# A change to a kernel

A Trainium2 kernel in raw Bass. Each change is traced through the code before it is run; then its result is given, and at the end why.

## The inputs

From the reference program:

~~~python
D_MODEL = 1024
BATCH = 1
SEQ = 512
DEPTH = 1
CHUNK = 64
Q_BLOCK = 128
HEAD_DIM = 64
H_FOX = 8
H_CHK = 8
W_FOX = H_FOX * HEAD_DIM
W_CHK = H_CHK * HEAD_DIM
LEFT_CHUNKS = 8
MAX_REL = 128
N_REL = 2 * MAX_REL + 1
N_BRANCH = 2
D_FF = 4 * D_MODEL
EPS = 1e-6
NEG = -1e30
N_IN = 3 * W_FOX + H_FOX + 3 * W_CHK + N_BRANCH * D_MODEL
SPLITS = tuple(np.cumsum([W_FOX, W_FOX, W_FOX, H_FOX, W_CHK, W_CHK, W_CHK]).tolist())
DEPTH_2 = 2
N_EVEN = (DEPTH_2 + 1) // 2
N_ODD = DEPTH_2 // 2
DN_ALPHA = (2.0 * DEPTH_2) ** 0.25
DN_BETA = (8.0 * DEPTH_2) ** -0.25
LN_EPS = 1e-5
RMS_EPS = 1e-6
GLA_HEADS = 4
GLA_DK = 64
GLA_DV = 128
GLA_GATE_RANK = 16
GLA_TAU = 16.0
GLA_QK = GLA_HEADS * GLA_DK
GLA_V = GLA_HEADS * GLA_DV
GLA_SPLITS = (GLA_QK, GLA_QK, GLA_V, GLA_V, GLA_GATE_RANK)
GLA_IN = sum(GLA_SPLITS)
GLA_OFFSETS = tuple(int(o) for o in np.cumsum(GLA_SPLITS)[:-1])
RW_HEADS = 8
RW_N = 64
RW_W = RW_HEADS * RW_N
RW_DECAY_RANK = 64
RW_A_RANK = 64
RW_GATE_RANK = 160
def setup_inputs(seed=0):
    out = dict(first_inputs(seed))
    for name, value in second_inputs(seed + 1).items():
        if name != "x":
            out[name + "_2"] = value
    return out
def setup_inputs(seed=0):
    import zlib
    import numpy as np
    out = dict(_drawn_inputs(seed))
    spreads = {}
    factors = {'norm1': 7.732,
     'norm2': 3.188,
     'gla_gate_b_2': 7.721,
     'gla_norm_g_2': 8.0,
     'rwkv_w2_2': 2.979,
     'rwkv_a0_2': 8.0,
     'rwkv_k_k_2': 8.0,
     'rwkv_k_a_2': 8.0,
     'rwkv_r_k_2': 3.261,
     'rwkv_ln_g_2': 8.0,
     'rwkv_ln_b_2': 8.0,
     'mla_q_norm_g_2': 8.0,
     'mla_w_q_b_2': 3.131,
     'mla_kv_norm_g_2': 8.0}
    for name, (base, spread) in spreads.items():
        noise = np.random.default_rng([zlib.crc32(name.encode()), seed]).standard_normal(out[name].shape)
        drawn = base * np.exp(spread * noise) if base else spread * noise
        out[name] = __import__('jax').numpy.asarray(drawn.astype(out[name].dtype))
    for name, factor in factors.items():
        out[name] = (out[name] * factor).astype(out[name].dtype)
    return out
~~~

## The kernel

This version passes the check below. Parts that the changes do not touch are left out, as marked.

~~~python
import math
from contextlib import ExitStack
import numpy as np
import concourse.bass as bass
from concourse import mybir
F32 = mybir.dt.float32
F32R = mybir.dt.float32r
BF16 = mybir.dt.bfloat16
I32 = mybir.dt.int32
ACT = mybir.ActivationFunctionType
ALU = mybir.AluOpType
AX = mybir.AxisListType
P = 128
T = 512
D = 1024
KD = D // P
NT = T // P
# ... lines 18 to 22 left out
RNCH = T // RC
# ... lines 24 to 27 left out
DN_ALPHA = 4.0 ** 0.25
# ... lines 29 to 32 left out
    def __init__(self, sem):
        self.sem, self.base = sem, 0
    def at(self, n):
        return self.sem, n + self.base
class Chain:
    def __init__(self, eng, signal, before=0):
        self.eng, self.counter, self.before, self.n = eng, signal, before, 0
# ... lines 40 to 44 left out
    def __init__(self, nc, ctx):
        self.nc, self.ctx, self.counters, self.stage_no, self.named = nc, ctx, {}, 0, 0
    def sb(self, ctx, name, shape, dtype=F32, side="left"):
# ... lines 48 to 55 left out
    def sig(self, name):
        if name not in self.counters:
            self.counters[name] = Signal(self.ctx.enter_context(self.nc.semaphore(name)))
        return self.counters[name]
# ... lines 60 to 72 left out
    nc, ctx = core.nc, core.ctx
    core.x = core.sb(ctx, "x", [P, KD, T])
    core.ident = core.sb(ctx, "ident", [P, P])
    core.ones = core.sb(ctx, "ones", [P, 32])
    core.mean_ones = core.sb(ctx, "mean_ones", [P, P])
    core.head_ones = core.sb(ctx, "head_ones", [P, P])
    core.centre = core.sb(ctx, "centre", [P, P])
    core.head_ident = core.sb(ctx, "head_ident", [P, HD])
    core.chunk_mask = core.sb(ctx, "chunk_mask", [P, P], BF16)
    core.tri = core.sb(ctx, "tri", [P, 2, P])
    core.in_chunk = core.sb(ctx, "in_chunk", [P, CPT, HD])
    core.scan_keep = core.sb(ctx, "scan_keep", [P, T])
    core.pick_pair_head = core.sb(ctx, "pick_pair_head", [P, 4, P])
    core.of_own_half = core.sb(ctx, "of_own_half", [P, HD])
# ... lines 87 to 93 left out
    for layer in range(2):
        for half in range(2):
            vectors += [(f"ln_g{layer}{half}", A["ln_g_2"][layer, half]),
                        (f"ln_b{layer}{half}", A["ln_b_2"][layer, half])]
    places, at = [], 0
# ... lines 99 to 104 left out
    core.places, core.row_tiles = places, -(-at // P)
    core.vec = core.sb(ctx, "vec", [P, core.row_tiles * P])
    core.v = {name: core.vec[:, at:at + n] for name, _, at, n in places}
# ... lines 108 to 143 left out
    core.AH = core.sb(ctx, "act_hi", [P, KD, T], F32R)
    core.AL = core.sb(ctx, "act_lo", [P, KD, T], F32R)
class Span:
    def __init__(self, signal, n):
        self.sem, self.before = signal.sem, signal.base
        signal.base += n
    def at(self, n):
        return self.sem, n + self.before
class Load:
    def __init__(self, n, kt, pieces, width, room):
        self.n, self.kt, self.pieces, self.width, self.room = n, kt, pieces, width, room
class Part:
    def __init__(self, weights, g, n, load):
        self.weights, self.g, self.n, self.load = weights, g, n, load
        assert n <= KD * P
# ... lines 159 to 163 left out
    def __init__(self, weights, g, n, pair, which):
        super().__init__(weights, g, n, pair.loads[which in "cd"])
        self.pair, self.which = pair, which
    def raw_there(self):
        w, i = self.weights, self.pair.i
        first, second = (w.landed_at(load) for load in self.pair.loads)
        return {"a": [first], "b": [w.sums.at(4 * i + 2)], "c": [w.sums.at(4 * i + 4)], "d": [second]}[self.which]
    def sources(self):
        S, (_, (_, a22)) = self.pair.seven.S, self.pair.blocks()
        found = {"a": self.weights.raw_of(self.pair.loads[0])[:, 0:2 * T], "b": S[:, 0:2 * T], "c": S[:, 2 * T:4 * T],
                 "d": a22}[self.which]
        return [(slice(0, self.n), found)]
class Pair:
    def __init__(self, weights, i, loads):
        self.weights, self.i, self.loads = weights, i, loads
    def blocks(self):
        return [self.weights.halves_of(load, self.seven) for load in self.loads]
class Weights:
    LOADS = 3
    def __init__(self, core, ctx):
        self.parts, self.loads, self.pairs = [], [], 0
# ... lines 185 to 187 left out
        self.hi, self.lo, self.used = core.sig("w_hi_ready"), core.sig("w_lo_ready"), core.sig("w_used")
        self.sums, self.made = core.sig("w_sums"), core.sig("seven_made")
        self.kept, self.added = core.sig("seven_kept"), core.sig("seven_added")
# ... lines 191 to 195 left out
        load.before, self.users[room] = self.users.get(room), load
        self.loads.append(load)
        return load
    def add(self, kt, tiles, pieces, width=P):
        load = self.add_load(kt, pieces, width, self.singles % self.LOADS)
        self.singles += 1
        part = Part(self, len(self.parts), kt * tiles * width, load)
        load.freed = [self.lo.at(part.g + 1)]
        self.parts.append(part)
        return part
    def add_pair(self, kt, first, second):
        rooms = self.pairs % 2, self.LOADS - self.pairs % 2
        pair = Pair(self, self.pairs, [self.add_load(kt, pieces, P, room) for pieces, room in zip((first, second), rooms)])
        pair.loads[1].pair = pair
        self.pairs += 1
        self.singles = -(-self.singles // self.LOADS) * self.LOADS
        pair.parts = [PairPart(self, len(self.parts) + n, T if which == "d" else 2 * T, pair, which)
                      for n, which in enumerate("abcd")]
        self.parts += pair.parts
        pair.loads[0].freed = [self.sums.at(4 * pair.i + 4), self.lo.at(pair.parts[0].g + 1)]
        pair.loads[1].freed = [self.lo.at(pair.parts[3].g + 1)]
# ... lines 217 to 237 left out
        for k0, kt, at, width, src in load.pieces:
# ... lines 239 to 245 left out
    def loads_before(self, e, n):
        n = min(n, len(self.loads))
        for i in range(self.issued, n):
# ... lines 249 to 254 stand in the diff
    def bind(self, operand, ready, epilogue):
        self.operand, self.ready, self.epilogue = operand, ready, epilogue
    def part(self, u):
        return self.parts[u // self.group]
    def starts(self, u, k):
        return self.part(u) if k == 0 and u % self.group == 0 else None
    def ends(self, u, k):
        last = u % self.group == self.group - 1 or u == self.tiles - 1
# ... lines 263 to 268 stand in the diff
    def __init__(self, weights, name, tiles, kt, pieces):
        self.name, self.tiles, self.kt, self.group = name, tiles, kt, 1
        self.pairs = [weights.add_pair(kt, pieces(u), pieces(u + 1)) for u in range(0, tiles, 2)]
        self.parts = [part for pair in self.pairs for part in pair.parts]
    def bind_seven(self, seven):
        self.seven = seven
        for pair in self.pairs:
            pair.seven = seven
    def starts(self, u, k):
        return None
# ... lines 279 to 282 left out
    def __init__(self, weights, name, kt, pieces):
        self.name, self.tiles, self.kt, self.group, self.parts = name, 1, kt, 1, []
        self.load = weights.add_load(kt, pieces, self.WIDTH, weights.LOADS + 1)
    def keep_weights(self, core, ctx):
        self.load.tile = core.sb(ctx, f"w32_{self.name}", [P, self.kt * self.WIDTH])
    def starts(self, u, k):
        return None
# ... lines 290 to 304 left out
class TokenJob(Job):
    def __init__(self, weights, name, kt, pieces, together=1):
        self.name, self.tiles, self.kt, self.group, self.together = name, NT, kt, NT, together
        self.parts = [weights.add(2, 1, pieces(k), T) for k in range(0, kt, 2)]
    def starts(self, u, k):
        return self.parts[k // 2] if u == 0 and k % 2 == 0 else None
    def ends(self, u, k):
        return self.parts[k // 2] if u == NT - 1 and k % 2 else None
    def factors(self, g, s, k):
        w_hi, w_lo = (w[:, k % 2 * T:k % 2 * T + T] for w in g.split_of(self.parts[k // 2]))
        hi, lo = (x[:, s.u * P:(s.u + 1) * P] for x in self.operand(s, k))
        return (hi, w_hi), (lo, w_hi), (hi, w_lo)
def columns(w, first, kt):
    view = w.rearrange("(k p) n -> p k n", p=P)
    return lambda u: [(0, kt, 0, P, view[:, :, first + u * P:first + u * P + P])]
WHOLE = slice(0, T)
HALVES = (slice(0, T // 2), slice(T // 2, T))
EDGE = 4
class Sub:
    def __init__(self, job, u, cols, group=1):
        self.job, self.u, self.cols, self.group = job, u, cols, group
        self.pair = job.pairs[u // 2] if isinstance(job, SevenJob) else None
        self.starts = [job.starts(u, k) if cols.start == 0 else None for k in range(job.kt)]
        self.ends = [job.ends(u, k) if cols.stop == T else None for k in range(job.kt)]
# ... lines 329 to 335 stand in the diff
        self.late = range(0)
        on_boundary(core, ctx, "w_gap", 512)
        self.w_hi = [core.sb(ctx, f"w_hi{r}", [P, KD * P], F32R) for r in range(self.SLOTS)]
        self.w_lo = [core.sb(ctx, f"w_lo{r}", [P, KD * P], F32R) for r in range(self.SLOTS)]
        self.first, self.end = jobs[0].parts[0].g, jobs[-1].parts[-1].g + 1
        self.subs = []
        tiles = [(j, u) for j in jobs for u in range(j.tiles)]
        starts = {j.name: next(n for n, tile in enumerate(tiles) if tile[0] is j) for j in jobs}
        starts["end"] = len(tiles)
        self.edges = {}
        n = 0
        while n < len(tiles):
            behind = next((name for name in norms if starts[name] == n + self.tail_of(name)), None)
            ahead = next((name for name in norms if starts[name] == n), None)
            if behind or ahead:
                self.edges[behind or ahead, "tail" if behind else "head"] = len(self.subs)
                edge = self.tail_of(behind) if behind else EDGE
                for h in range(2):
                    for i in range(edge):
                        group = 1 if behind else (EDGE, 2)[h] if i == 0 else 0 if i < (EDGE, 2)[h] else 1
                        self.subs.append(Sub(*tiles[n + i], HALVES[h], group))
# ... lines 357 to 373 stand in the diff
                four = [4 * (s.pair.i % 2) + i for i in range(4)]
                s.banks, s.befores = [self.bank[b] for b in four], [before.get(b) for b in four]
# ... lines 376 to 394 left out
            epilogue = s.job.epilogue
# ... lines 396 to 404 left out
        self.made, self.made_act = Span(core.sig("g_made_dve"), made), Span(core.sig("g_made_act"), made_act)
    def tail_of(self, name):
        return self.tails.get(name, EDGE)
    def start_of(self, job):
        return next(s.n for s in self.subs if s.job is job)
    def last_sub(self, job, u):
        return [s for s in self.subs if s.job is job and s.u == u][-1]
    def sub_of(self, job, u, half):
        return next(s for s in self.subs if s.job is job and s.u == u and s.cols in (WHOLE, HALVES[half]))
# ... lines 414 to 440 left out
        parts = self.weights.parts
# ... lines 442 to 447 left out
    def split_high(self, e, part):
        w = self.weights
        for there in part.raw_there():
            e.wait_ge(*there)
        if self.first + self.SLOTS <= part.g < self.end:
            e.wait_ge(*w.used.at(part.g - self.SLOTS + 1))
        for at, src in part.sources():
            last = e.activation(self.split_of(part)[0][:, at], src, ACT.Copy)
        last.then_inc(w.hi.sem, 1)
    def split_low(self, e, part):
        w = self.weights
        e.wait_ge(*w.hi.at(part.g + 1))
        w_hi, w_lo = self.split_of(part)
        for at, src in part.sources():
            last = e.tensor_tensor(w_lo[:, at], src, w_hi[:, at].bitcast(F32), ALU.subtract)
        last.then_inc(w.lo.sem, 1)
    def multiply(self, e, group, between):
        w = self.weights
        kt = group[0].job.kt
        for k in range(kt):
# ... lines 468 to 480 stand in the diff
                    last.then_inc(w.used.sem, 1)
                elif k == kt - 1:
                    last.then_inc(self.partial.sem, 1)
    def run(self, *hooks):
# ... lines 485 to 487 left out
        def _(e):
# ... lines 489 to 494 left out
        def _(e):
# ... lines 496 to 500 left out
        def _(e):
# ... lines 502 to 578 left out
    def scalar(self, e, a, b):
        return
# ... lines 581 to 597 left out
    def __init__(self, core, g, jobs, norm, high_at, low_at, sums_at, made_at, extra, extra_free, splits, free=None,
                 high_free=None):
        self.core, self.g, self.w, self.norm, self.splits, self.free = core, g, core.weights, norm, splits, free
        self.high_free = high_free
        self.subs = [s for s in g.subs if s.job in jobs and s.group]
        name = core.name_of_next
        self.hi, self.lo = (core.alias(name(f"t_{s}"), [P, 4, 4, T // 2], F32R, at) for s, at in
                            (("hi", high_at), ("lo", low_at)))
# ... lines 606 to 609 left out
        self.kept = core.alias(name("kept"), [P, T // 2], F32, made_at + 5 * T * 2)
        self.extra = [core.alias(name("w32"), [P, T], F32, at)[:, :] for at in extra]
        self.extra_free = extra_free
        self.whole, self.made = Span(core.sig("t_whole"), 8), Span(core.sig("t_made"), 16)
# ... lines 614 to 774 left out
    def there(self, g, s):
        return g.dve_of(s)
# ... lines 777 to 780 left out
    def __init__(self, dst, func=None, scale=1.0):
        self.dst, self.func, self.scale = dst, func or ACT.Copy, scale
    def there(self, g, s):
        return g.act_of(s)
    def emptied(self, g, s):
        return g.act_of(s)
    def scalar(self, e, g, s):
        e.wait_ge(*g.finished(s))
        e.activation(self.dst(s.u)[:, s.cols], s.acc, self.func, scale=self.scale).then_inc(g.act.sem, 1)
    def vector(self, e, g, s):
        return
class KeepSum(Epilogue):
    DVE_STEPS = (2, 2)
    def __init__(self, dst, home=0):
        self.dst, self.home = dst, home
    def scalar(self, e, g, s):
        e.wait_ge(*g.finished(s))
        e.activation(self.dst, s.acc[self.home:self.home + NarrowJob.WIDTH, :], ACT.Copy).then_inc(g.act.sem, 1)
# ... lines 799 to 807 left out
    def scalar(self, e, g, s):
        e.wait_ge(*g.finished(s))
        for j in range(2):
            last = e.activation(self.dst(2 * s.u + j)[0:HD, s.cols], s.acc[HD * j:HD * j + HD, :], ACT.Copy,
                                scale=self.scale)
        last.then_inc(g.act.sem, 1)
class KeepShifted(Epilogue):
    def __init__(self, dst, share, shift, first=0, order=(0,)):
        self.dst, self.share, self.shift, self.shifted, self.order = dst, share, shift, shift.shifted, order
        self.rest = shift.rest[:, first:first + share.shape[1]]
    def scalar(self, e, g, s):
        e.wait_ge(*g.finished(s))
        g.dve_through(e, s.n - 2)
        u = self.order[s.u]
        e.activation(self.shifted[:, s.n % 2, 1:T], s.acc[:, 0:T - 1], ACT.Identity, scale=self.share[:, u:u + 1])\
         .then_inc(g.act.sem, 1)
# ... lines 824 to 829 left out
class Shift(Hook):
    def __init__(self, core, ctx, shares, shifted):
        self.shares, self.shifted = shares, shifted
        self.rest = core.sb(ctx, "shift_rest", [P, sum(share.shape[1] for share in shares)])
        self.made = Span(core.sig("shift_made"), 1 + len(shares))
    def wait(self, e):
        e.wait_ge(*self.made.at(1 + len(self.shares)))
    def vector_after(self, e, n):
        if n == self.behind:
            e.memset(self.shifted[:, :, 0:1], 0.0).then_inc(self.made.sem, 1)
            at = 0
            for share in self.shares:
                rest = self.rest[:, at:at + share.shape[1]]
                e.tensor_scalar(rest, share, -1.0, 1.0, ALU.mult, ALU.add).then_inc(self.made.sem, 1)
# ... lines 844 to 855 stand in the diff
         .then_inc(g.dve.sem, 1)
class ReluSquared(Epilogue):
    DVE_STEPS, ACT_STEPS = (1, 1), 1
    def __init__(self, r, y, high, low):
        self.r, self.y, self.high, self.low = r, y, high, low
    def emptied(self, g, s):
        return g.made_act.at(s.made_act)
    def scalar(self, e, g, s):
# ... lines 864 to 866 left out
        e.activation(r, s.acc, ACT.Relu).then_inc(g.made_act.sem, 1)
# ... lines 868 to 880 left out
    def __init__(self, core, tiles, *places):
        super().__init__(*places)
        self.squared, self.placed = Span(core.sig("seven_square"), tiles), Span(core.sig("seven_low"), tiles // 2)
# ... lines 884 to 908 left out
    def __init__(self, gate, y, high, low):
        self.gate, self.y, self.high, self.low = gate, y, high, low
# ... lines 911 to 942 left out
    def __init__(self, core, pairs, *tiles):
        super().__init__(*tiles)
        self.placed = Span(core.sig("seven_low"), pairs)
# ... lines 946 to 971 left out
    def __init__(self, gates, y, high, low, gates_ready):
        self.gates, self.y, self.high, self.low, self.gates_ready = gates, y, high, low, gates_ready
    def emptied(self, g, s):
        return g.made.at(s.made - 1) if s.u % 2 else g.dve_of(s)
    def scalar(self, e, g, s):
        if s.u % 2:
            e.wait_ge(*g.made.at(s.made))
            e.activation(self.high(s.u // 2), self.gates[:, s.u // 2, :], ACT.Copy).then_inc(g.act.sem, 1)
# ... lines 980 to 996 left out
    def __init__(self, core, src, high, low, after=(-1,) * KD):
        self.src, self.high, self.low, self.after = src, high, low, after
        self.hi, self.lo = Span(core.sig("lead_hi"), len(after)), Span(core.sig("lead_lo"), len(after))
        self.free = [None] * len(after)
# ... lines 1001 to 1015 left out
    def __init__(self, core, tile, func, after):
        self.tile, self.func, self.after = tile, func, after
        self.done = Span(core.sig("through"), len(after))
# ... lines 1019 to 1025 left out
    def __init__(self, k, cols, h, after, before):
        self.k, self.cols, self.h, self.after, self.before = k, cols, h, after, before
# ... lines 1028 to 1329 left out
def behind(core, gemm, name, before, **kinds):
    tail = gemm.edges[name, "tail"]
# ... lines 1332 to 1338 stand in the diff
def rms_between(core, g, name, before, g_vec, in_place):
    tail, head, a, b, kinds = behind(core, g, name, before, g=g_vec, in_place=in_place, eps=1e-6)
    squares = [Square(k, WHOLE, 0, tail - EDGE + k, tail - EDGE + (k | 3) + 1.5) for k in range(EDGE)]
# ... lines 1342 to 1346 left out
def ln_between(core, g, name, before, layer, half):
    tail, head, a, b, kinds = behind(core, g, name, before, g=core.v[f"ln_g{layer}{half}"],
                                     b=core.v[f"ln_b{layer}{half}"], eps=1e-5)
# ... lines 1350 to 1356 stand in the diff
    EARLY, LATE = (0, 1), (2, 3)
# ... lines 1358 to 1673 left out
    def __init__(self, core, ctx):
        self.core, self.tile = core, core.sb(ctx, "wide_mask", [P, T], BF16)
        self.made = Span(core.sig("wide_mask"), 2)
# ... lines 1677 to 1684 left out
    def __init__(self, core, src, high, low, steps, free):
        self.src, self.high, self.low, self.steps, self.free = src, high, low, steps, free
        self.hi, self.lo = Span(core.sig("split_hi"), KD), Span(core.sig("split_lo"), KD)
# ... lines 1688 to 1718 left out
    def place(self, g, n):
        self.g, self.n = g, n
# ... lines 1721 to 1787 left out
class Rope(Hook):
    STEPS = 12
    def __init__(self, core, ctx, A, scratch_at, first):
# ... lines 1791 to 1799 left out
        self.loaded, self.marked = Span(core.sig("rope_loaded"), 32), Span(core.sig("rope_marked"), 2)
# ... lines 1801 to 1807 stand in the diff
    def add_again(self, x, places):
        self.again = x, places, Span(self.core.sig("rope_again"), 16 * len(places))
# ... lines 1810 to 1813 left out
    def swap(self, e, n):
        x, swapped, there, _, _, _, (swaps, _, _), part = self.tiles[n]
        e.wait_ge(*there)
        for two in range(2):
            e.dma_start(swapped[part.start + two:part.stop:2, :], x[part.start + 1 - two:part.stop:2, :]).then_inc(swaps.sem, 16)
    def place(self, e, n):
        x, _, _, behind, places, _, (_, turned, placed), _ = self.tiles[n]
        e.wait_ge(*turned.at(3 if behind is not None else 3 * NT))
        for rows, dst in places:
            e.dma_start(dst, x[rows, :]).then_inc(placed.sem, 16)
    def turn(self, e, n):
# ... lines 1825 to 1828 left out
        for q in quarters:
            e.tensor_tensor(swapped[:, q], swapped[:, q], self.sine[:, q], ALU.mult).then_inc(turned.sem, 1)
            e.tensor_tensor(x[:, q], x[:, q], self.cosine[:, q], ALU.mult).then_inc(turned.sem, 1)
        e.wait_ge(*turned.at(2 * NT))
        for q in quarters:
            e.tensor_tensor(x[:, q], x[:, q], swapped[:, q], ALU.add).then_inc(turned.sem, 1)
    def load(self, e):
# ... lines 1836 to 1839 left out
        e.affine_select(out=self.parity[:, :], in_=self.parity[:, :], compare_op=ALU.not_equal, fill=-1.0, base=0,
# ... lines 1841 to 1852 stand in the diff
            self.place(e, n)
    def vector_after(self, e, n):
# ... lines 1855 to 1857 left out
        for x, swapped, there, behind, _, scale, (swaps, turned, _), part in self.tiles:
            if n == behind:
                x, swapped = x[part, :], swapped[part, :]
                e.wait_ge(*there)
                e.wait_ge(*self.table.at(2))
                e.wait_ge(*swaps.at(32))
                e.scalar_tensor_tensor(out=swapped, in0=swapped, scalar=scale, in1=self.sine[part, :], op0=ALU.mult,
                                       op1=ALU.mult).then_inc(turned.sem, 1)
                e.scalar_tensor_tensor(out=x, in0=x, scalar=scale, in1=self.cosine[part, :], op0=ALU.mult, op1=ALU.mult)\
                 .then_inc(turned.sem, 1)
                e.wait_ge(*turned.at(2))
                e.tensor_tensor(x, x, swapped, ALU.add).then_inc(turned.sem, 1)
# ... lines 1870 to 1905 left out
    def __init__(self, rope, free):
        self.rope, self.free = rope, free
# ... lines 1908 to 1911 left out
    def __init__(self, rope):
        self.rope = rope
# ... lines 1914 to 1916 left out
    def __init__(self, signal, names):
        self.counter, self.names = signal, list(names)
        self.index = {name: n + 1 for n, name in enumerate(self.names)}
        assert len(self.index) == len(self.names)
        self.marked = 0
# ... lines 1922 to 1925 left out
    def at(self, name, it=0, ahead=0):
        return self.counter.at(it * len(self.names) + (ahead * len(self.names) + self.index[name]))
# ... lines 1928 to 1930 left out
    def __init__(self, signal, names):
        super().__init__(signal, len(names))
        self.index, self.marked = {name: n + 1 for n, name in enumerate(names)}, 0
# ... lines 1934 to 2410 left out
def rwkv_chunks_stage(core, rw, decay, rate, gate, o, o_at, G, F, spare, at):
# ... lines 2412 to 2446 left out
    BANKS, FIRST = 7, 4
# ... lines 2448 to 2854 left out
            def add(p, j, power, old, new, part):
                e.wait_ge(*dve.of(f"X{power // 2}{j}.{p}"))
                dve.mark(tt(new[:, :, 1, :], old[:, :, 1, :], part, ALU.add), f"X{power}{j}.{p}")
# ... lines 2858 to 3251 left out
    def __init__(self, states, alpha):
        super().__init__(states.early, scale=1.0 / alpha)
# ... lines 3254 to 3257 left out
def plan(core, A):
# ... lines 3259 to 3261 left out
    def add(name, tiles, kt, pieces, group=1):
        jobs[name] = Job(w, name, tiles, kt, pieces, group)
# ... lines 3264 to 3296 left out
    odd = A["mla_w_in_2"][0]
    odd_k = odd.rearrange("(k p) n -> p k n", p=P)
    q_b = A["mla_w_q_b_2"][0].rearrange("(k p) (h n) -> p k h n", p=P, h=MLA_H)
# ... lines 3300 to 3306 stand in the diff
                                                            for t in range(2)], group=2)
# ... lines 3308 to 3314 stand in the diff
            if layer and c == len(CHUNKS) - 1:
# ... lines 3316 to 3336 left out
def first_attentions(core, ctx, A, scratch, o, o_at, wide, wide_at):
    J, nc = core.jobs, core.nc
    values_at = nc.sbuf_base
# ... lines 3340 to 3392 left out
def mix_and_ffn(core, ctx, A, o, o_at, wide, wide_at):
# ... lines 3394 to 3406 left out
    def hidden_ready(up):
        def ready(e, s, k):
            if s.n == g.start_of(s.job):
                low = up.epilogue
                e.wait_ge(*(low.low_there(g, g.last_sub(up, k)) if isinstance(low, SevenRelu) else g.dve_of(g.last_sub(up, k))))
        return ready
    def mixed_ready(e, s, k):
        if s.u == 0:
            e.wait_ge(*g.dve_of(g.last_sub(J["branch"], 2 * k + 1)))
# ... lines 3416 to 3419 left out
    for c in range(4):
        tiles = r, y, tile_of(hid_hi), tile_of(hid_lo)
        J[f"up{c}"].bind(act, lambda e, s, k: norm2.wait(e, s, k), SevenRelu(core, KD, *tiles) if c else ReluSquared(*tiles))
# ... lines 3423 to 3429 left out
    J["glr"].bind(lambda s, k: core.x[:, k, :], lambda e, s, k: e.wait_ge(*final.scaled.at(2 * KD)), KeepSum(wide[0:NarrowJob.WIDTH, 15, :]))
# ... lines 3431 to 3443 left out
    there = lambda name, u: g.act_of(g.last_sub(J[name], u))
# ... lines 3445 to 3449 left out
    splits = [g.start_of(J["down0"]) + 2 + k for k in range(4)]
    seven = SevenProducts(core, g, [J[f"up{c}"] for c in range(1, 4)], norm2, wide_at, wide_at + KD * T * 4, o_at, o_at + 4 * T * 4,
                          (o_at + 7 * T * 4, gate_at), [norm2.lo_at(1, KD - 1), norm2.lo_at(1, KD - 2)], splits,
                          free=g.dve_of(g.last_sub(J["branch"], 2 * KD - 1)))
# ... lines 3454 to 3466 stand in the diff
            tiles = r, y, tile_of(hid_hi), tile_of(hid_lo)
            seven = isinstance(J[up], SevenJob)
            J[up].bind(act, lambda e, s, k: self.first_norm.wait(e, s, k),
# ... lines 3470 to 3478 left out
    def x_ready(self, e, s, k):
        if s.u == 0:
            self.first_norm.wait_placed(e)
    def hidden_ready(self, up):
        def ready(e, s, k):
            if s.n == self.g.start_of(s.job):
                low = up.epilogue
                e.wait_ge(*(low.placed.at(k + 1) if isinstance(low, SevenSilu) else self.g.dve_of(self.g.last_sub(up, 2 * k + 1))))
        return ready
    def norms(self, g, behind_ffn):
        J, layer = self.core.jobs, self.layer
# ... lines 3490 to 3493 left out
def even_out_to_end(core, ctx, A, o, o_at, out):
# ... lines 3495 to 3497 left out
    norm_at = core.wide_at + KD * size
# ... lines 3499 to 3501 left out
    hid_hi, hid_lo = (core.sb(ctx, f"hid_{s}", [P, KD, T], F32R) for s in ("hi", "lo"))
# ... lines 3503 to 3509 stand in the diff
    early = lambda u: (first_half, second_half)[u // 4][:, u % 4, :]
    states = States(core, o, wide[:, 0:4, :], decay, wide[:, 8:12, :], wide[:, 4:8, :], gate, wide[:, 12, :],
# ... lines 3512 to 3515 left out
    values_at = core.wide_at
# ... lines 3517 to 3519 left out
                   enumerate(("qr", "swapped")))
# ... lines 3521 to 3527 stand in the diff
        if s.u == 0:
            ffn.second_norm.wait_placed(e)
# ... lines 3530 to 3537 left out
    J["k_pe"].bind(lambda s, k: core.x[:, k, :], lambda e, s, k: ffn.second_norm.wait_placed(e), KeepSum(k_pe[turning, :], HD))
# ... lines 3539 to 3541 left out
    for quad in range(4):
        J[f"kn{quad}"].bind(operand_of(kv_hi, kv_lo), always, KeepHeads(lambda h, quad=quad: ks[:, quad % 2, h, :]))
        J[f"qr{quad}"].bind(act, q_normed, Keep(lambda u, quad=quad: qr[:, quad % 2, :]))
        J[f"qn{quad}"].bind(act, always, KeepHeads(lambda h, quad=quad: qs[:, quad % 2, h, :], scale=scale))
# ... lines 3546 to 3557 stand in the diff
                   level=(head + 6,), root=(head + 9,), scale=(head + 8,), readers=(v0,),
                   ready=lambda k, h: J["kv"].epilogue.there(g, g.sub_of(J["kv"], k, 1)))
    there = [g.last_sub(J["q"], k).n for k in range(6)]
    q_norm = Norm(core, tile_of(o), 6, [Square(k, WHOLE, 0, there[k], there[min(k | 3, 5)] + 1.5) for k in range(6)],
                  tile_of(core.AH), tile_of(core.AL), g=core.v["q_g"], eps=1e-6, features=MLA_Q, spans=(WHOLE,),
                  level=(v0 - 1,), root=(v0 + 3,), scale=(v0 + 2,), readers=(g.start_of(J["qr0"]),), lane=1,
# ... lines 3564 to 3572 stand in the diff
    rope.add(k_pe, swapped[:, 1, :], g.dve_of(g.last_sub(J["k_pe"], 0)), v0 + 3,
# ... lines 3574 to 3579 left out
    def ready(e, n):
        if n % 8 == 0:
            e.wait_ge(*g.act_of(g.last_sub(J[f"qn{n // 16}"], n // 8 % 2)))
        if n % 16 == 0:
            if n == 0:
                wide_mask.wait(e)
                rope.wait(e, 0)
            elif n == 16:
                rope.wait_again(e)
            rope.wait(e, n // 16 + 1)
# ... lines 3590 to 3593 left out
    places = []
    for quad in range(4):
# ... lines 3596 to 3600 left out
        else:
            places += [span[0][0] + place for place in LAST_PLACES]
    mla = PairAttention(core, bank[2:8], places, of_quad(qs), of_quad(ks),
# ... lines 3604 to 3617 stand in the diff
        left = behind + (i + 0.5) / n * total
        for sub, t in span:
# ... lines 3620 to 3624 left out
class TokenResidual(Epilogue):
    ACT_TAKES = (0, 0)
    def __init__(self, token_end, half):
        self.token_end, self.half = token_end, half
    def scalar(self, e, g, s):
        return
    def vector(self, e, g, s):
        x = self.token_end.rows(s.u, self.half)
        e.wait_ge(*g.finished(s))
        e.wait_ge(*self.token_end.kept.at(2 * s.u + self.half + 1))
        e.tensor_tensor(x, x, s.acc, ALU.add).then_inc(g.dve.sem, 1)
class TokenEnd(Hook):
    def __init__(self, core, ctx, A, out, x_at, rows_at):
# ... lines 3638 to 3646 left out
        self.levelled, self.inverted = Span(core.sig("end_levelled"), NT), Span(core.sig("end_inverted"), NT)
        self.rooted = Span(core.sig("end_rooted"), NT)
# ... lines 3649 to 3655 stand in the diff
    def gpsimd(self, e):
        e.wait_ge(*self.rows_free)
# ... lines 3658 to 3679 stand in the diff
                e.activation(self.root[:, t:t + 1], self.inverse[:, t:t + 1], ACT.Sqrt).then_inc(self.rooted.sem, 1)
    def vector_after(self, e, m):
# ... lines 3682 to 3690 left out
    def finish(self, e, t):
        mean, var = self.moments[:, t, 0:1], self.moments[:, t, 1:2]
        level, inverse, root = (s[:, t:t + 1] for s in (self.level, self.inverse, self.root))
# ... lines 3694 to 3696 left out
        e.tensor_scalar(level, var, 1e-5, None, ALU.add).then_inc(self.levelled.sem, 1)
        e.wait_ge(*self.levelled.at(t + 1))
        e.reciprocal(inverse, level).then_inc(self.inverted.sem, 1)
# ... lines 3700 to 3767 left out
~~~

## The check

Each version is built for the chip and then run in the instruction-level simulator with its race detector on. The run must end, and the outputs must be finite and agree with the reference within bounds. A version can fail by a data race, a semaphore race, a deadlock, NaN or inf, wrong values, a read of memory that it has not written, or a refusal by the build. The simulator fills memory that was never written with NaN and refuses most reads of bytes that still belong to an earlier tile.

## Change 1, to the kernel above

~~~diff
--- before.py
+++ after.py
@@ -249,6 +249,7 @@
             self.load(e, i)
         self.issued = max(self.issued, n)
 class Job:
+    SKIP = 0
     def __init__(self, weights, name, tiles, kt, pieces, group=1):
         self.name, self.tiles, self.kt, self.group = name, tiles, kt, group
         self.parts = [weights.add(kt, min(group, tiles - u), pieces(u)) for u in range(0, tiles, group)]
@@ -263,6 +264,19 @@
         return self.part(u) if k == self.kt - 1 and last else None
     def factors(self, g, s, k):
         (w_hi, w_lo), at = g.split_of(self.part(s.u)), (s.u % self.group * self.kt + k) * P
+        hi, lo = (x[:, s.cols] for x in self.operand(s, k))
+        return (w_hi[:, at:at + P], hi), (w_hi[:, at:at + P], lo), (w_lo[:, at:at + P], hi)
+class LateJob(Job):
+    def __init__(self, weights, name, tiles, kt, skip, pieces):
+        self.name, self.tiles, self.kt, self.group, self.SKIP = name, tiles, kt, tiles, skip
+        self.parts = [weights.add(kt - skip, tiles, pieces)]
+    def bind(self, operand, ready, epilogue, banks, free):
+        super().bind(operand, ready, epilogue)
+        self.banks, self.free = banks, free
+    def starts(self, u, k):
+        return self.parts[0] if u == 0 and k == self.SKIP else None
+    def factors(self, g, s, k):
+        (w_hi, w_lo), at = g.split_of(self.parts[0]), (s.u * (self.kt - self.SKIP) + k - self.SKIP) * P
         hi, lo = (x[:, s.cols] for x in self.operand(s, k))
         return (w_hi[:, at:at + P], hi), (w_hi[:, at:at + P], lo), (w_lo[:, at:at + P], hi)
 class SevenJob(Job):
@@ -329,7 +343,7 @@
 class Gemm:
     BANKS, FEW = 6, 2
     def __init__(self, core, ctx, jobs, norms=(), first_parts=9, slots=5, few_banks=None, bank=None, given=0, few_first=None,
-                 pair=None, ahead=None, home=None, tails=None):
+                 outermost={}, ahead=None, home=None, tails=None):
         self.core, self.ctx, self.weights, self.jobs, self.early = core, ctx, core.weights, jobs, first_parts
         self.given, self.ahead, self.home, self.tails = given, ahead, home, tails or {}
         self.SLOTS = slots
@@ -357,17 +371,18 @@
                 n += edge
             else:
                 j, u = tiles[n]
-                together = j.together if isinstance(j, TokenJob) else 2 if isinstance(j, SevenJob) or (j, u) == (pair, 0) else 1
+                together = j.together if isinstance(j, TokenJob) else 2 if isinstance(j, SevenJob) else outermost.get(j, 1) if u == 0 else 1
                 for i in range(together):
-                    self.subs.append(Sub(j, u + i, WHOLE, 0 if i else together))
+                    self.subs.append(Sub(*tiles[n + i], WHOLE, 0 if i else together))
                 n += together
         self.bank = bank or [core.ps(ctx, f"acc{r}", [P, T]) for r in range(self.BANKS)]
         few, before = False, {}
         partial, made, made_act, acts, dves, found = 0, 0, 0, 0, 0, {}
         for n, s in enumerate(self.subs):
-            few = (few or s.job is few_banks) and not (s.job is pair and s.u == 2)
-            b = n % (self.FEW if few else States.ROOM if s.job is few_first else self.BANKS)
-            s.n, s.acc, s.before = n, self.bank[b][:, s.cols], before.get(b)
+            late = isinstance(s.job, LateJob)
+            few = (few or s.job is few_banks) and not late
+            b = s.job.banks[s.u] if late else n % (self.FEW if few else States.ROOM if s.job is few_first else self.BANKS)
+            s.n, s.acc, s.before = n, self.bank[b][:, s.cols], s.job.free if late else before.get(b)
             if s.pair is None:
                 before[b] = lambda s=s: s.job.epilogue.emptied(self, s)
             elif s.group:
@@ -468,13 +483,15 @@
             between(group[0].n + len(group) * k / kt, group[0].n + len(group) * (k + 1) / kt)
             for s in group:
                 j, part = s.job, s.starts[k]
-                if k == 0 and s.before:
+                if k < j.SKIP:
+                    continue
+                if k == j.SKIP and s.before:
                     e.wait_ge(*s.before())
                 if part:
                     e.wait_ge(*w.lo.at(part.g + 1))
                 j.ready(e, s, k)
                 first, second, third = j.factors(self, s, k)
-                e.matmul(s.acc, *first, start=(k == 0), stop=False)
+                e.matmul(s.acc, *first, start=(k == j.SKIP), stop=False)
                 e.matmul(s.acc, *second, start=False, stop=False)
                 last = e.matmul(s.acc, *third, start=False, stop=(k == kt - 1))
                 if s.ends[k]:
@@ -844,12 +861,12 @@
                 at += share.shape[1]
 class Residual(Epilogue):
     ACT_TAKES = (0, 0)
-    def __init__(self, core, alpha=1.0, x_ready=always):
-        self.x, self.alpha, self.x_ready = core.x, alpha, x_ready
+    def __init__(self, core, alpha=1.0, x_ready=always, first=0):
+        self.x, self.alpha, self.x_ready, self.first = core.x, alpha, x_ready, first
     def scalar(self, e, g, s):
         return
     def vector(self, e, g, s):
-        x = self.x[:, s.u, s.cols]
+        x = self.x[:, self.first + s.u, s.cols]
         e.wait_ge(*g.finished(s))
         self.x_ready(e, s, 0)
         e.scalar_tensor_tensor(out=x, in0=x, scalar=self.alpha, in1=s.acc, op0=ALU.mult, op1=ALU.add)\
@@ -1332,7 +1349,8 @@
     head = gemm.edges.get((name, "head"), len(gemm.subs))
     edge = gemm.tail_of(name)
     a, b = tail + edge - 1, tail + 2 * edge - 1
-    found = dict(ready=lambda k, h: before.epilogue.there(gemm, gemm.sub_of(before, k, h)), readers=(head, head + EDGE))
+    spots = before if isinstance(before, list) else [(before, k) for k in range(KD)]
+    found = dict(ready=lambda k, h: spots[k][0].epilogue.there(gemm, gemm.sub_of(*spots[k], h)), readers=(head, head + EDGE))
     if name != "end":
         found |= dict(high=tile_of(core.AH), low=tile_of(core.AL))
     return tail, head, a, b, found | kinds
@@ -1350,7 +1368,7 @@
     f = g.tail_of(name) // EDGE
     squares = [Square(k, HALVES[0], 0, a, a + 1 + 1.75 * f) for k in range(KD)]
     squares += [Square(k, HALVES[1], 1, b, head + 2.75) for k in range(KD)]
-    return LayerNorm(core, squares=squares, mean=(a + 1 + 0.5 * f, head + 0.5), centre=(a, b), level=(a + f, b),
+    return LayerNorm(core, squares=squares, mean=(a + 1 + 0.5 * f, head + 1.25), centre=(a, b), level=(a + f, b),
                      root=(a + 1 + 3.0 * f, head + 3.25), scale=([(b - f, 0, 4, 2, 1), (b, 4, KD, 2, 0)], b), halved=f == 2, **kinds)
 WINDOW = 2 * P
 class Start(Hook):
@@ -1801,7 +1819,7 @@
         self.made, self.table = Span(core.sig("rope_made"), self.STEPS + 1), Span(core.sig("rope_table"), 2)
     def add(self, x, swapped, there, behind, places, scale=1.0, part=slice(0, P)):
         n = len(self.tiles)
-        counts = [Span(self.core.sig("rope_swapped"), 32), Span(self.core.sig("rope_turned"), 3 if behind is not None else 3 * NT),
+        counts = [Span(self.core.sig(f"rope_swapped{n % 2}"), 32), Span(self.core.sig("rope_turned"), 3 if behind is not None else 3 * NT),
                   Span(self.core.sig("rope_placed"), 16 * len(places))]
         self.tiles.append((x, swapped, there, behind, places, scale, counts, part))
         return n
@@ -1841,12 +1859,12 @@
                         pattern=[[-2, HD]], channel_multiplier=1).then_inc(self.marked.sem, 1)
         e.wait_ge(*self.marked.at(2))
     def gpsimd(self, e):
+        self.swap(e, 1)
         self.place(e, 0)
-        self.swap(e, 1)
+        self.place(e, 1)
         x, places, placed = self.again
         for rows, dst in places:
             e.dma_start(dst, x[rows, :]).then_inc(placed.sem, 16)
-        self.place(e, 1)
         for n in range(2, len(self.tiles)):
             self.swap(e, n)
             self.turn(e, n)
@@ -3300,7 +3318,11 @@
     kv_b = A["mla_w_kv_b_2"][0].rearrange("(k p) (h n) -> p k h n", p=P, h=MLA_H)
     for layer, mixed in enumerate(("even_w_out_2", "mla_w_out_2")):
         if layer:
-            add("mix1", KD, KD, columns(A[mixed][0], 0, KD))
+            mix_k = A[mixed][0].rearrange("(k p) n -> p k n", p=P)
+            add("mix1_early", 2, 6, lambda u: [(0, 6, 0, P, mix_k[:, 0:6, (2 + u) * P:(3 + u) * P])])
+            add("mix1", 2, KD, columns(A[mixed][0], 0, KD))
+            jobs["mix1_late"] = LateJob(w, "mix1_late", 2, KD, 6, [(0, 2, t * P, P, mix_k[:, 6:KD, (2 + t) * P:(3 + t) * P]) for t in range(2)])
+            add("mix1_tail", 4, KD, columns(A[mixed][0], 4 * P, KD))
         for half in "ab" if layer == 0 else "":
             rows = A[mixed][0][T * (half == "b"):T * (half == "b") + T].rearrange("(k p) n -> p k n", p=P)
             add(f"mix0{half}", KD, 4, lambda u, rows=rows: [(0, 4, t * P, P, rows[:, :, (u + t) * P:(u + t + 1) * P])
@@ -3308,7 +3330,7 @@
         up, down = A["ffn_w_gate_up_2"][layer], A["ffn_w_down_2"][layer]
         for c, (first, n) in enumerate(CHUNKS):
             pieces = lambda u, first=first, up=up: columns(up, u % 2 * FFN2 + (first + u // 2) * P, KD)(0)
-            if layer == 0 and c or layer and c == 1:
+            if c:
                 jobs[f"up{layer}{c}"] = SevenJob(w, f"up{layer}{c}", 2 * n, KD, pieces)
             else:
                 add(f"up{layer}{c}", 2 * n, KD, pieces)
@@ -3454,13 +3476,13 @@
     g.run(lead, sigmoids, norm2, seven, final, shift, gla, core.first_pair)
     core.stage_no += 1
 class SwigluFfn:
-    def __init__(self, core, layer, tmp, hid_hi, hid_lo, mixed, token_end=None):
+    def __init__(self, core, layer, tmp, hid_hi, hid_lo, early, mixed, token_end=None):
         J = core.jobs
         self.core, self.layer = core, layer
         r, y = tmp
         act = operand_of(core.AH, core.AL)
-        self.names = mixed
-        self.mix = J[self.names[-1]]
+        self.names = [job.name for job in dict.fromkeys(job for job, _ in early + mixed)]
+        self.mix = mixed
         for c in range(len(CHUNKS)):
             up, down = f"up{layer}{c}", f"down{layer}{c}"
             self.names.append(up)
@@ -3503,7 +3525,7 @@
     qs, ks = (core.alias(f"mla_{s}", [P, 2, 4, T], F32, hid_at + n * KD * size) for n, s in enumerate("qk"))
     tmp_at = nc.sbuf_base
     tmp = [core.sb(ctx, f"tmp_{s}", [P, 2, T]) for s in "ry"]
-    ffn = SwigluFfn(core, 0, tmp, hid_hi, hid_lo, ["mix0a", "mix0b"])
+    ffn = SwigluFfn(core, 0, tmp, hid_hi, hid_lo, [(core.jobs["mix0a"], 0)], [(core.jobs["mix0b"], u) for u in range(KD)])
     wide = core.wide
     assert core.recurrent_at == hid_at
     decay, first_half, gate, second_half = core.recurrent
@@ -3521,7 +3543,8 @@
     pair_attention_space(core, ctx, (o_at + 6 * size, norm_at, norm_at + 2 * size))
     act = operand_of(core.AH, core.AL)
     end = TokenEnd(core, ctx, A, out, values_at, norm_at + 4 * size)
-    odd = SwigluFfn(core, 1, tmp, hid_hi, hid_lo, ["mix1"], token_end=end)
+    mixed = [(J[name], u) for name, n in (("mix1", 2), ("mix1_late", 2), ("mix1_tail", 4)) for u in range(n)]
+    odd = SwigluFfn(core, 1, tmp, hid_hi, hid_lo, [(J["mix1_early"], 0)], mixed, token_end=end)
     def normed(e, s, k):
         ffn.second_norm.wait(e, s, k)
     def x_placed(e, s, k):
@@ -3546,12 +3569,15 @@
     names = ffn.names + ["kv", "q", "k_pe"]
     names += ["v0", "kn0", "qr0", "qn0", "v1", "qr1", "kn1", "qn1", "qr2", "kn2", "qn2", "qr3", "kn3", "qn3"]
     split = MixSplit(core, tile_of(o), tile_of(core.AH), tile_of(core.AL), SPLIT_STEPS, core.weights.used.at(J["qn3"].parts[-1].g + 1))
-    J["mix1"].bind(act, split.ready, Residual(core, DN_ALPHA, x_placed))
+    J["mix1_early"].bind(act, split.ready, Residual(core, DN_ALPHA, x_placed, 2))
+    J["mix1"].bind(act, split.ready, Residual(core, DN_ALPHA))
+    J["mix1_late"].bind(act, always, Residual(core, first=2), (2, 3), lambda: split.attention.exped.at(split.attention.UNITS))
+    J["mix1_tail"].bind(act, always, Residual(core, DN_ALPHA, first=4))
     g = Gemm(core, ctx, [J[name] for name in names + odd.names], norms=("up00", "kv", "up10"), few_banks=J["v1"], bank=bank, given=8,
-             few_first=J["mix0a"], pair=J["mix1"], tails={"up00": KD})
+             tails={"up00": KD}, few_first=J["mix0a"], outermost={J["mix1_early"]: 2, J["mix1"]: 4})
     states.g = g
     ffn.norms(g, "kv")
-    end.place(g, core.stat_bank, J["down11"], J["up12"], (J["last0"], J["last1"]), g.made.at(g.last_sub(J["up11"], 15).made))
+    end.place(g, core.stat_bank, J["down11"], J["last0"], (J["last0"], J["last1"]), g.made.at(g.last_sub(J["up12"], 15).made))
     head, v0 = g.edges["kv", "head"], g.start_of(J["v0"])
     kv_norm = Norm(core, tile_of(o, 6), 2, [Square(k, WHOLE, 0, head + 4 + k, head + 7) for k in range(2)],
                    tile_of(kv_hi), tile_of(kv_lo), g=core.v["kv_g"], eps=1e-6, features=MLA_KV, spans=(WHOLE,),
@@ -3564,9 +3590,9 @@
                   free=kv_norm.summed.at(2), free_bank=kv_norm.inverted.at(1),
                   ready=lambda k, h: J["q"].epilogue.there(g, g.sub_of(J["q"], k, 1)))
     odd.norms(g, None)
-    rope = Rope(core, ctx, A, values_at, g.start_of(J["up00"]) + 5)
+    rope = Rope(core, ctx, A, values_at, g.start_of(J["up00"]) + 4)
     wide_mask = WideMask(core, ctx)
-    splits = [g.start_of(J["down00"]) + 3 + k for k in range(4)]
+    splits = [g.start_of(J["down00"]) + 2 + k for k in range(4)]
     extra = norm_at + 14 * KD * P, tmp_at + size
     even_seven = SevenProducts(core, g, [J["up01"], J["up02"]], ffn.first_norm, core.wide_at, o_at, norm_at, norm_at + 8 * KD * P,
                                extra, [ffn.first_norm.hi.at(2 * KD), g.act_of(g.last_sub(J["up00"], 10))], splits, high_free=rope.table.at(2))
@@ -3604,14 +3630,14 @@
                         lambda kt, head: v[:, kt, HD * head:HD * head + HD], tile_of(o), causal, ready, turn=3, split=split)
     split.attention = mla
     splits = [g.start_of(J["down10"]) + 2 + k for k in range(4)]
-    odd_seven = SevenProducts(core, g, [J["up11"]], odd.first_norm, core.wide_at, o_at, norm_at, norm_at + 8 * KD * P,
+    odd_seven = SevenProducts(core, g, [J["up11"], J["up12"]], odd.first_norm, core.wide_at, o_at, norm_at, norm_at + 8 * KD * P,
                               (norm_at + 14 * KD * P, tmp_at + size), [g.dve_of(g.last_sub(J["up10"], 11))], splits)
-    g.late = range(g.start_of(J["v1"]), g.start_of(J["mix1"]))
+    g.late = range(g.start_of(J["v1"]), g.start_of(J["mix1_early"]))
     g.run(wide_mask, states, RopeLoad(rope, states.dve.of("lo3")), ffn.first_norm, even_seven, ffn.second_norm, kv_norm, RopeFirst(rope), q_norm, rope, mla,
           odd.first_norm, odd_seven, end)
     core.stage_no += 1
 SPLIT_STEPS = (51, 52, 53, 54, 55, 57)
-LAST_PLACES = [0.5, 0.7, 0.9] + [1.03 + 0.11 * n for n in range(13)]
+LAST_PLACES = [0.5, 0.7, 0.9] + [1.04 + 0.22 * n for n in range(9)] + [3.02 + 0.33 * n for n in range(4)]
 def places_over(span, n, behind):
     total, found = sum(t for _, t in span) - behind, []
     for i in range(n):
@@ -3649,7 +3675,7 @@
         self.centred, self.done = Span(core.sig("end_centred"), 2 * NT), Span(core.sig("end_done"), 2 * NT)
     def place(self, g, bank, before, beside, last, rows_free):
         self.g, self.bank, self.before, self.rows_free = g, bank, before, rows_free
-        self.turn_at = g.start_of(beside) + 2
+        self.turn_at = g.start_of(beside) + 2.0
         self.subs = [[g.last_sub(job, t) for job in last] for t in range(NT)]
     def rows(self, t, half):
         return self.x[:, t, half * T:(half + 1) * T]
@@ -3658,22 +3684,25 @@
         for dst, src in zip((self.g_rows, self.b_rows), self.sources):
             e.dma_start(dst[:, :], src.partition_broadcast(P)).then_inc(self.loaded.sem, 16)
     def tensor(self, e, a, b):
-        for n in range(2 * NT):
-            if a <= self.turn_at + n < b:
-                t, half = divmod(n, 2)
-                if n == 0:
+        for t in range(NT):
+            if a <= self.turn_at + t / 2 < b:
+                if t == 0:
                     e.wait_ge(*self.g.dve_of(self.g.last_sub(self.before, KD - 1)))
-                if n >= 2:
-                    e.wait_ge(*self.kept.at(n - 1))
-                for k in range(4):
-                    last = e.transpose(self.bank[n % 2][:, k * P:(k + 1) * P],
-                                       self.core.x[:, 4 * half + k, t * P:(t + 1) * P], self.core.ident[:, :])
-                last.then_inc(self.turned.sem, 1)
+                    e.wait_ge(*self.rows_free)
+                for half in range(2):
+                    if t:
+                        e.wait_ge(*self.kept.at(2 * t + half - 1))
+                    for k in range(4):
+                        last = e.transpose(self.bank[half][:, k * P:(k + 1) * P],
+                                           self.core.x[:, 4 * half + k, t * P:(t + 1) * P], self.core.ident[:, :])
+                    last.then_inc(self.turned.sem, 1)
+    def scalar(self, e, a, b):
+        for t in range(NT):
+            if a <= self.turn_at + t / 2 < b:
+                for half in range(2):
+                    e.wait_ge(*self.turned.at(2 * t + half + 1))
+                    e.activation(self.rows(t, half), self.bank[half][:, :], ACT.Copy).then_inc(self.kept.sem, 1)
     def scalar_after(self, e, m):
-        n = m - self.turn_at
-        if 0 <= n < 2 * NT:
-            e.wait_ge(*self.turned.at(n + 1))
-            e.activation(self.rows(*divmod(n, 2)), self.bank[n % 2][:, :], ACT.Copy).then_inc(self.kept.sem, 1)
         for t in range(NT):
             if m == self.subs[t][1].n:
                 e.wait_ge(*self.inverted.at(t + 1))
~~~

### Trace

1. Hunks, in order.
- `Job.SKIP`, new `LateJob`: a job that starts at k = SKIP, with its own banks and `free`.
- `Gemm`: `pair` becomes `outermost`; a group may cross jobs; `few` ends at a late job.
- `multiply`: skips k < SKIP; wait and `start` move to k == SKIP.
- `Residual.first`; `behind` takes a list of (job, u) spots; the LayerNorm half-1 mean moves from head+0.5 to head+1.25.
- Rope: `rope_swapped` is split by parity; GpSimd order changes; first step one sub earlier.
- `plan`: mix1 becomes early (2 tiles, k 0–5), mix1 (2 tiles), late (2 tiles, k 6–7), tail (4 tiles); up12 becomes a `SevenJob`.
- `SwigluFfn` names, bindings, `splits`, `LAST_PLACES`.
- `TokenEnd`: moved beside last0, waits `rows_free`, copies in `scalar`.

2. Arithmetic of the cut mix1. Output tiles: mix1 gives 0, 1; early and late have `first=2`, so x tiles 2, 3; tail has `first=4`, so 4–7. Weight columns agree: `(2 + u) * P` for early, `(2 + t) * P` for late, `4 * P` for tail. K rows are 0:6 and 6:8. Early applies `DN_ALPHA`, late uses alpha 1.0, so x = alpha*x + S(0..5) + S(6..7). Each tile is scaled exactly once.

3. `LateJob` weights. `weights.add(2, 2, pieces)` makes n = 512. `factors` uses (u*2 + k - 6)*P: u=0 gives 0, 128; u=1 gives 256, 384. The ordinary grouped job uses (u*kt + k)*P with pieces at t*P, the same layout at kt=2. The loader line is left out. `starts` fires at u=0, k=6; inherited `ends` with group 2 fires at u=1, k=7. The used order is mix1 u0, u1, late, matching part numbers and `names` order.

4. Groups. Tiles from early: 0–1 early, 2–3 mix1, 4–5 late, 6–9 tail. `outermost` gives 2 at tile 0 and 4 at tile 2, so the second group is mix1 u0, u1, late u0, u1, all with kt = 8. Tile 6 satisfies start(up10) = 6 + 4, so the tail edge is exactly the tail job. No tile is cut across the edge.

5. Banks. While `few` holds, early at N, N+1 and mix1 at N+2, N+3 take n%2, two distinct banks each. mix1 waits for early's `emptied`. Late takes 2 and 3 with `free` = `exped.at(UNITS)`. Attention owns `bank[2:8]`; is every reader of 2 and 3 covered? `exped` covers scores; whether 2 and 3 hold scores only is in lines left out. At k=6 the PE first passes mix1's `split.ready`. Afterwards tail uses n%6: 2 and 3 wait on late, 0 and 1 on mix1, 4 and 5 come after the PE has passed the split of k=7.

6. `start=(k == j.SKIP)`: late's first matmul clears its bank's written bits, and only one group lives in each of these banks, so the rule in the Trainium skill's PSUM page on two groups open in one bank is not touched. Late's `ready` is `always`; its k=6 and k=7 operands are guarded by mix1 u0's wait, earlier in the same PE order.

7. Same-engine read after write on x tile 2: early writes it on VectorE, late reads it on VectorE. The Trainium skill's VectorE page says program order alone does not make this safe. Late waits for `finished(late)`; the PE issued late after mix1, whose `e.wait_ge(*s.before())` waited for early's `dve` count. That chain orders it. `x_placed` was also waited by early on that queue.

8. Can early hang on the attention? It seems that the last quad's places count from the last qn3 sub, so early spans [1, 3), each k 0.33 wide. Units 51–59 lie at 1.04, 1.26, 1.48, 1.70, 1.92, 2.14, 2.36, 2.58, 2.80. `SPLIT_STEPS` 51, 52, 53, 54, 55, 57 serve k = 0..5:
- k=0 covers to 1.33, with 51 issued.
- k=3 covers to 2.33, with 54 issued.
- k=5 covers to 3.0, with 57 issued at 2.36.

Units 60–63 lie at 3.02–4.01, before k=3 of the group [3, 7); tiles 6 and 7 are wanted at k=6. `LAST_PLACES` has 3+9+4 = 16 entries. An epilogue of early u0 placed ahead of step 57 on VectorE would block; the order inside `run` is left out. The before version had the last units in the second half of its pair group as well, which required deferral then.

9. LayerNorm mean at head+1.25: in the head group of 4 this falls before k=2 of 0.5-wide steps. k=0, 1 need half-0 tiles scaled in (b-f, 0, 4), before step b. Tiles 4–7 at b are needed only at k=4, head+2. No cycle appears.

10. `behind` with spots: k=2, 3 map to late u 0, 1, whose `there` counts the final write of those x tiles. `sub_of` finds WHOLE subs. Norm writes to AH follow means that need every tile, hence after the PE's reads.

11. Rope. swap(1) now precedes place(0), so tiles 0 and 1 may both have swaps outstanding; parity semaphores keep their increments apart. swap(2) comes after place(1), which waits for `turned` of tile 1, itself after the swap wait. `rope_turned` increments of tiles 0 and 1 come from VectorE in order. place(0) and place(1) share `rope_placed`: no printed line orders the wait for tile 0 before place(1)'s increments. The old order had place(1) later with no such line either, so the move does not create it. `wait` is left out. The repeat copy now waits for tile 1's turn, well before n == 16.

12. `TokenEnd`. up12 as a seven job uses all eight banks, including the transpose banks. The tensor hook waits for down11's residual and `rows_free` = up12's last `made`. Slots: t=1 half 0 waits kept 1, half 1 waits kept 2; t=3 waits 5, 6; each is the copy of the same bank. Scalar waits `turned` 2t+half+1. Places +2, +2.5, +3, +3.5 are inside last0. `TokenResidual` waits for `kept`, but the PE needs no last0 residual before its transposes, as six banks are in rotation. The rows alias the seven area at `core.wide_at`, free by `rows_free`; the GpSimd load waits for it as well. `last_sub(J["up12"], 15)` needs 16 tiles; `CHUNKS` is left out.

13. Two seven jobs for layer 1 use the structure layer 0 already had with up01 and up02. The earlier split and Rope starts only shift issue; `high_free` and `RopeLoad` still gate them.

14. Forecast: no certain fault found. The riskiest access is late's write of banks 2 and 3, closed by `exped.at(split.attention.UNITS)` if those are score banks; next come the `rope_placed` wait and the `TokenEnd` banks. A pass is expected, and a race would be the likeliest alternative.

Verdict before the run: it passes the check (chance of passing: 73 in 100).

### Result

The version failed with a semaphore race.

~~~text
SemaphoreRace: PE (I-17350) waits for semaphore $223 rope_placed >= 64, which can be met by Pool (I-13110) (incremented it to 16), Pool (I-13111) (incremented it to 32), Pool (I-13112) (incremented it to 48), Pool (I-13113) (incremented it to 64) and also by Pool (I-13115) (incremented it to 80), Pool (I-13116) (incremented it to 96), Pool (I-13117) (incremented it to 112), Pool (I-13118) (incremented it to 128): on hardware the wait may pass after either.
~~~

## Trying a fix

Step 11 raised `rope_placed` but wrongly cleared the move. PE waits for 64, the four copies of `place(0)` (I-13110 to I-13113). The increments of I-13115 to I-13118, which are `place(1)`, may fill that count. Before, `swap(1)` followed `place(0)` on the Pool queue, and `place(1)` waits for `turned` of tile 1, which VectorE raises after `swaps.at(32)`; that likely put tile 1's increments behind tile 0's. The change issues `swap(1)` first, so its completion says nothing about `place(0)`. A repair can order tile 1's increments after the 64 counted ones. A Pool wait before `place(1)` does so, keeps the early swap and takes no further semaphore. Later tiles still swap after the preceding `place`.

~~~diff
--- before.py
+++ after.py
@@ -1862,4 +1862,5 @@
         self.swap(e, 1)
         self.place(e, 0)
+        self.wait(e, 0)
         self.place(e, 1)
         x, places, placed = self.again
~~~

`wait` is left out, but `rope.wait(e, 0)` is likely the very wait for 64 in the message. On Pool it puts `place(1)` after all four increments of tile 0, so the PE's wait can be met by those alone. `place(0)` needs nothing later from Pool, so no deadlock should follow. The remaining risk is a fault behind this one, in the late banks, the second seven job or `TokenEnd`. Chance of passing: 74 in 100.

The patched version passed the check.

The pass confirms that ordering `place(1)` behind tile 0's full count is enough for the check; the patched version was not run on a chip. It cures the fault: a real wait was added. It gives up overlap between the two batches of copies, while the early `swap(1)` stays. The body of `wait` is left out, so the try's reading of it was a guess, which the pass agrees with. Moving `self.swap(e, 1)` back behind `place(0)` would likely do too, but takes back that line.

## Why change 1 failed

The rule: on a wait for at least a count, an increment that was not counted is safe if it is ordered after the wait or after the increments counted. The Trainium skill's DMA page gives the chip's side: of two DMAs in flight on one semaphore, the later's early completions can fill the count. Before the change, tile 1's `turned` wait likely gave the second order. On a chip this wait could pass before tile 0's rows have all landed; not run.

The trace in hindsight. Step 11 went wrong. It saw the hazard, "no printed line orders the wait for tile 0 before place(1)'s increments", then dismissed it because "The old order had place(1) later with no such line either". It asked only whether the increments follow the wait for tile 0, and did not follow the chain from `self.swap(e, 1)` through `turned`, whose start the diff moves. It also did not ask whether tile 1's increments came after tile 0's, which would have been enough.

The diff gives neighbouring tiles separate `rope_swapped` semaphores, probably because both swaps may now be outstanding. The same question, put to `rope_placed`, which stays shared, would have shown the race before the run.

Step 14 listed the `rope_placed` wait only as a secondary risk under a pass.

Step 5's worry over banks 2 and 3, and the `TokenEnd` banks that step 14 named, stand unchanged in the patched version, so they were no faults for this check. Step 8's "It seems" about the places was never settled by printed lines.

To carry over. When a reorder puts two batches of DMAs that count on one semaphore next to each other, check that the second's increments come after the first's full count or after the wait for it. A DMA that used to stand between them, and whose completion the second batch waited for, may have been the protection.
